# Last key tile of the chunked-attention value product: one 256-column matmul into the neighbouring PSUM bank, joined on ScalarE and VectorE

A Trainium2 kernel in raw Bass, reviewed for correctness before it was run.

## The reference

~~~python
import jax, jax.numpy as jnp
from jax import lax
import numpy as np
D_MODEL = 2048
BATCH = 1
SEQ = 512
DEPTH = 2
CHUNK = 64
HEAD_DIM = 64
D_MIX = D_MODEL
A_HEADS = (D_MIX // 2) // HEAD_DIM
A_WIDTH = A_HEADS * HEAD_DIM
A_LEFT_CHUNKS = 8
A_BAND = (A_LEFT_CHUNKS + 1) * CHUNK
MAX_REL_DIST = 128
B_HEADS = (D_MIX - A_WIDTH) // HEAD_DIM
B_WIDTH = B_HEADS * HEAD_DIM
B_KV_HEADS = max(1, B_HEADS // 8)
B_KV_WIDTH = B_KV_HEADS * HEAD_DIM
B_WINDOW = 128
B_BAND_CHUNKS = max(1, B_WINDOW // CHUNK)
B_BAND = B_BAND_CHUNKS * CHUNK
ROPE_THETA = 10000.0
EPS = 1e-6
NEG = -1e30
COL_SIZES = [A_WIDTH, A_WIDTH, A_WIDTH, A_WIDTH, B_WIDTH, B_KV_WIDTH, B_KV_WIDTH, B_WIDTH]
D_IN = sum(COL_SIZES)
SPLITS = [int(v) for v in np.cumsum(COL_SIZES)[:-1]]
kernel_name = "hybrid_chunked_relbias_swa_sink_gated"
def rmsnorm(x, g):
    xf = x.astype(jnp.float32)
    y = xf * lax.rsqrt(jnp.mean(xf * xf, axis=-1, keepdims=True) + EPS)
    return (y * g.astype(jnp.float32)).astype(x.dtype)
def rope_tables(s):
    inv_freq = 1.0 / (ROPE_THETA ** (jnp.arange(0, HEAD_DIM, 2, dtype=jnp.float32) / HEAD_DIM))
    ang = jnp.arange(s, dtype=jnp.float32)[:, None] * inv_freq[None, :]
    return jnp.cos(ang)[None, :, None, :], jnp.sin(ang)[None, :, None, :]
def apply_rope(x, cos, sin):
    xf = x.astype(jnp.float32)
    x1, x2 = jnp.split(xf, 2, axis=-1)
    out = jnp.concatenate([x1 * cos - x2 * sin, x2 * cos + x1 * sin], axis=-1)
    return out.astype(x.dtype)
def chunk_relbias_attention(q, k, v, rel_bias):
    b, s, h, d = q.shape
    nc = s // CHUNK
    left = A_LEFT_CHUNKS * CHUNK
    kp = jnp.pad(k, ((0, 0), (left, 0), (0, 0), (0, 0)))
    vp = jnp.pad(v, ((0, 0), (left, 0), (0, 0), (0, 0)))
    qi = jnp.arange(CHUNK)[:, None] + left
    kj = jnp.arange(A_BAND)[None, :]
    rel_idx = jnp.clip(qi - kj, -MAX_REL_DIST, MAX_REL_DIST) + MAX_REL_DIST
    bias = rel_bias.astype(jnp.float32)[:, rel_idx]
    scale = d ** -0.5
    def one_chunk(c):
        start = c * CHUNK
        qc = lax.dynamic_slice_in_dim(q, start, CHUNK, axis=1)
        kc = lax.dynamic_slice_in_dim(kp, start, A_BAND, axis=1)
        vc = lax.dynamic_slice_in_dim(vp, start, A_BAND, axis=1)
        sc = jnp.einsum('bqhd,bkhd->bhqk', qc, kc,
                        preferred_element_type=jnp.float32) * scale + bias[None]
        valid = (start - left + jnp.arange(A_BAND)) >= 0
        sc = jnp.where(valid[None, None, None, :], sc, NEG)
        p = jax.nn.softmax(sc, axis=-1)
        return jnp.einsum('bhqk,bkhd->bqhd', p.astype(v.dtype), vc)
    out = lax.map(one_chunk, jnp.arange(nc))
    return jnp.moveaxis(out, 0, 1).reshape(b, s, h, d)
def swa_sink_gqa(q, k, v, sinks):
    b, s, hq, d = q.shape
    hkv = k.shape[2]
    g = hq // hkv
    nc = s // CHUNK
    pad = B_BAND_CHUNKS - 1
    qc = q.reshape(b, nc, CHUNK, hkv, g, d)
    kc = jnp.pad(k.reshape(b, nc, CHUNK, hkv, d), ((0, 0), (pad, 0), (0, 0), (0, 0), (0, 0)))
    vc = jnp.pad(v.reshape(b, nc, CHUNK, hkv, d), ((0, 0), (pad, 0), (0, 0), (0, 0), (0, 0)))
    kb = jnp.concatenate([kc[:, i:i + nc] for i in range(B_BAND_CHUNKS)], axis=2)
    vb = jnp.concatenate([vc[:, i:i + nc] for i in range(B_BAND_CHUNKS)], axis=2)
    scale = d ** -0.5
    sc = jnp.einsum('bcqhgd,bckhd->bchgqk', qc, kb,
                    preferred_element_type=jnp.float32) * scale
    key_chunk = jnp.arange(nc)[:, None] - pad + (jnp.arange(B_BAND) // CHUNK)[None, :]
    valid = key_chunk >= 0
    sc = jnp.where(valid[None, :, None, None, None, :], sc, NEG)
    sink = sinks.astype(jnp.float32).reshape(hkv, g)[None, None, :, :, None, None]
    m = jnp.maximum(jnp.max(sc, axis=-1, keepdims=True), sink)
    e = jnp.exp(sc - m)
    p = e / (jnp.sum(e, axis=-1, keepdims=True) + jnp.exp(sink - m))
    out = jnp.einsum('bchgqk,bckhd->bcqhgd', p.astype(v.dtype), vb)
    return out.reshape(b, s, hq, d)
def hybrid_layer(x, norm_g, w_in, rel_bias, sinks, w_out, cos, sin):
    b, s, _ = x.shape
    h = rmsnorm(x, norm_g)
    proj = jnp.einsum('bsd,de->bse', h, w_in)
    aq, ak, av, ag, bq, bk, bv, bg = jnp.split(proj, SPLITS, axis=-1)
    ya = chunk_relbias_attention(aq.reshape(b, s, A_HEADS, HEAD_DIM),
                                 ak.reshape(b, s, A_HEADS, HEAD_DIM),
                                 av.reshape(b, s, A_HEADS, HEAD_DIM), rel_bias)
    ya = ya.reshape(b, s, A_WIDTH) * jax.nn.silu(ag)
    qb = apply_rope(bq.reshape(b, s, B_HEADS, HEAD_DIM), cos, sin)
    kb = apply_rope(bk.reshape(b, s, B_KV_HEADS, HEAD_DIM), cos, sin)
    yb = swa_sink_gqa(qb, kb, bv.reshape(b, s, B_KV_HEADS, HEAD_DIM), sinks)
    yb = yb.reshape(b, s, B_WIDTH) * jax.nn.silu(bg)
    y = jnp.einsum('bse,ed->bsd', jnp.concatenate([ya, yb], axis=-1), w_out)
    return x + y
def setup_inputs(seed: int = 0) -> dict:
    key = jax.random.key(seed)
    ks = jax.random.split(key, 8)
    x = jax.random.normal(ks[0], (BATCH, SEQ, D_MODEL), jnp.float32)
    norm_g = 1.0 + 0.02 * jax.random.normal(ks[1], (DEPTH, D_MODEL), jnp.float32)
    w_in = jax.random.normal(ks[2], (DEPTH, D_MODEL, D_IN), jnp.float32) * (D_MODEL ** -0.5)
    a_rel_bias = 0.1 * jax.random.normal(ks[3], (DEPTH, A_HEADS, 2 * MAX_REL_DIST + 1), jnp.float32)
    b_sinks = 0.5 * jax.random.normal(ks[4], (DEPTH, B_HEADS), jnp.float32)
    w_out = jax.random.normal(ks[5], (DEPTH, D_MIX, D_MODEL), jnp.float32) * (D_MIX ** -0.5)
    final_norm_g = 1.0 + 0.02 * jax.random.normal(ks[6], (D_MODEL,), jnp.float32)
    return {"x": x, "norm_g": norm_g, "w_in": w_in, "a_rel_bias": a_rel_bias,
            "b_sinks": b_sinks, "w_out": w_out, "final_norm_g": final_norm_g}
def reference(x, norm_g, w_in, a_rel_bias, b_sinks, w_out, final_norm_g):
    cos, sin = rope_tables(x.shape[1])
    for l in range(DEPTH):
        x = hybrid_layer(x, norm_g[l], w_in[l], a_rel_bias[l], b_sinks[l], w_out[l], cos, sin)
    return rmsnorm(x, final_norm_g)
_drawn_inputs = setup_inputs
def setup_inputs(seed=0):
    import zlib
    import numpy as np
    out = dict(_drawn_inputs(seed))
    spreads = {}
    factors = {'norm_g': 8.0, 'a_rel_bias': 8.0, 'b_sinks': 8.0, 'final_norm_g': 2.79}
    for name, (base, spread) in spreads.items():
        noise = np.random.default_rng([zlib.crc32(name.encode()), seed]).standard_normal(out[name].shape)
        drawn = base * np.exp(spread * noise) if base else spread * noise
        out[name] = __import__('jax').numpy.asarray(drawn.astype(out[name].dtype))
    for name, factor in factors.items():
        out[name] = (out[name] * factor).astype(out[name].dtype)
    return out
~~~

## The kernel before

This version passed the check below.

Parts that the change does not touch are left out, as marked.

~~~python
from contextlib import ExitStack
import numpy as np
import concourse.bass as bass
from concourse import mybir
F32 = mybir.dt.float32
F32R = mybir.dt.float32r
ALU = mybir.AluOpType
ACT = mybir.ActivationFunctionType
P = 128
SEQ = 512
D_MODEL = 2048
DEPTH = 2
HEAD_DIM = 64
CHUNK = 64
A_WIDTH = 1024
B_WIDTH = 1024
KV_WIDTH = 128
REL = 257
EPS = 1e-6
ROPE_THETA = 10000.0
SCALE = HEAD_DIM ** -0.5
NEG = -1e30
LOWEST = 3.0e38
KT = D_MODEL // P
QT = SEQ // P
PAIRS = A_WIDTH // P
PTS = 4
KC = KT // PTS
A_SLOTS = 4 * PAIRS
IN_TILES = (4 * A_WIDTH + 2 * B_WIDTH + 2 * KV_WIDTH) // P
OUT_TILES = D_MODEL // P
TILES = IN_TILES + OUT_TILES
E_A = 8
UNITS_B = PAIRS // 2
E_B = 4
STEPS_B = UNITS_B * E_B
E_LAYER = PAIRS * E_A + STEPS_B
V_LAYER = PAIRS + 1
ROPES = PAIRS + 1
ROWS_IN, ROWS_OUT = PTS - 1, 3
ROWS_LAYER = ROWS_IN + ROWS_OUT
SUM_FIRST = 2
SUM_END = (OUT_TILES // 2, OUT_TILES // 2 - 1)
SUM_K = 5
CHUNKS = (("s", 0), ("s", 1), ("s", 2), ("s", 3), ("s", 4), ("p", 0), ("p", 1), ("p", 2))
BLOCKS = 7 * P
PLAIN = 4 * P
N_PLAIN = KT // 2 - SUM_K
SUM_PLACES = 3
SUM_TURNS = tuple(len(range(p, SUM_K, SUM_PLACES)) for p in range(SUM_PLACES))
PLAIN_FIRST = (SUM_PLACES * BLOCKS, SUM_PLACES * BLOCKS + PLAIN, SUM_PLACES * BLOCKS - PLAIN)
W11, W12, S3, W22, S1, S2, S4 = range(7)
PV_A = (6, 11)
TURN_A = tuple(range(2, 2 + E_A))
SCORES_B = (2, 5, 8, 11, 15, 18, 21, 24, 28, 31, 34, 37, 41, 44, 47, 50)
TURN_AT = 3
VALUES_AT = 5
TILES_B = (("q", 2), ("q", 3), ("g", 0), ("q", 4), ("q", 5), ("g", 1), ("q", 6), ("q", 7),
           ("g", 2), ("g", 3), ("g", 4), ("g", 5), ("g", 6), ("g", 7))
POINTS_B = PTS * len(TILES_B)
Q_AT = (12, 24, 38)
GATED_AT = (16, 25, 37, 41, 45, 49, 55, 57)
N_SET = 4
WARM = 17
X_TILES = (1, 1, 2, 2, 2, 4, 4)
X_FIRST = tuple(sum(X_TILES[:c]) for c in range(len(X_TILES)))
EXT = 640
PT_STEP = 384
PT_A = 1664
Q_B = 2048
ARENA = SEQ * 2 + 2 * PT_A
N_CONST = 6
def trunk(nc, xT, w, rb, sinks, gains, cos, sin, eye, flip, ext, xs, out):
    with ExitStack() as ctx:
        def sb(name, shape, dt=F32):
            return ctx.enter_context(nc.sbuf_tensor(name, shape, dt))
        def bank(name):
            return ctx.enter_context(nc.psum_tensor(name, [P, SEQ], F32))
        def sem(name):
            return ctx.enter_context(nc.semaphore(name))
        with nc.sbuf_tensor("strips_tables", [P, 4, SEQ], F32) as strips_tables:
# ... lines 82 to 106 left out
        scrap = sb("scrap", [P, 2])
        nmax = sb("nmax", [P, 2, 4])
        psum_e = sb("psum_e", [P, 2, 4])
        sink_e = sb("sink_e", [P, 2, 4])
        denom = sb("denom", [P, 2, 4])
        rden = sb("rden", [P, 2, 4])
        t_q, t_k, t_sw, t_ot, t_gate, t_graw, t_cos = (temp[:, i, :] for i in range(7))
        t_v = t_q
        res = [t_q, t_k]
        sq = [t_sw, t_ot]
        acc = [t_graw, t_gate]
        ext_sb = temp[0:2 * PAIRS * DEPTH, 0:2, :].rearrange("p a b -> p (a b)")[:, 0:EXT]
        a_v = v_st[:, 0:1024].rearrange("p (t c) -> p t c", t=QT)
        v_own = v_st[:, 0:1024].rearrange("p (g t c) -> p g t c", g=2, t=QT)
        v_shift = v_st[:, 1024:2048].rearrange("p (g t c) -> p g t c", g=2, t=QT)
        q_st = arena[:, 0:2 * SEQ].rearrange("p (h c) -> p h c", h=2)
        pt_hi = arena[:, 2 * SEQ:2 * SEQ + PT_A]
        pt_lo = arena[:, 2 * SEQ + PT_A:2 * SEQ + 2 * PT_A]
        q_b = arena[:, 0:Q_B].rearrange("p (r n h c) -> p r n h c", r=2, n=SEQ // CHUNK, h=2)
        pt_b = [arena[:, Q_B + part * 2 * SEQ:Q_B + (part + 1) * 2 * SEQ].rearrange("p (b c) -> p b c", b=2)
                for part in range(2)]
        k_hi2, k_lo2 = k_st[:, 0, :, :], k_st[:, 1, :, :]
        ps_proj = [bank("ps_proj0"), bank("ps_proj1")]
        ps_s2 = ctx.enter_context(nc.psum_tensor("ps_s", [P, 2, SEQ], F32))
        ps_s = [ps_s2[:, 0, :], ps_s2[:, 1, :]]
        ps_t = [bank("ps_t0"), bank("ps_t1")]
        ps_o = [bank("ps_o0"), bank("ps_o1")]
        const_in = sem("const_in")
        gains_in = sem("gains_in")
        const_set = sem("const_set")
        rb_in = sem("rb_in")
        ext_made = sem("ext_made")
        ext_out = sem("ext_out")
        x_in = [sem(f"x_in{c}") for c in range(len(X_TILES))]
        w_in = [sem("w_in0"), sem("w_in1")]
        w_first = [[sem(f"w_first{n}_{c}") for c in range(PTS - 1)] + [w_in[n % 2]] for n in range(3)]
        w_hi_second = sem("w_hi_second")
# ... lines 144 to 171 left out
        rope_cos = sem("rope_cos")
        rope_done = sem("rope_done")
        v_turned = sem("v_turned")
        v_hi_done = sem("v_hi_done")
        v_done = sem("v_done")
        strips_in = sem("strips_in")
        s_done = sem("s_done")
        biased = sem("biased")
        low_biased = sem("low_biased")
        exp_done = sem("exp_done")
        den_done = sem("den_done")
        rden_done = sem("rden_done")
        normed = sem("normed")
        turned = sem("turned")
        pt_hi_done = sem("pt_hi_done")
        pt_done = sem("pt_done")
        o_done = sem("o_done")
        o_half = sem("o_half")
        o_sum = sem("o_sum")
        y_done = sem("y_done")
        y_hi_done = sem("y_hi_done")
        y_lo_done = sem("y_lo_done")
        res_in = [sem("res_in0"), sem("res_in1")]
        s_low = sem("s_low")
        sink_copied = sem("sink_copied")
        out_made = sem("out_made")
        half_done = sem("half_done")
        sum_in = [sem(f"sum_in{i}") for i in range(SUM_PLACES)]
        plain_in = [sem(f"plain_in{i}") for i in range(N_PLAIN)]
        strips_set = sem("strips_set")
        tables_in = sem("tables_in")
        w_summed = sem("w_summed")
        multiplied = sem("multiplied")
        y_summed = sem("y_summed")
        y_sum_hi = sem("y_sum_hi")
        y_sum_lo = sem("y_sum_lo")
        p1_copied = sem("p1_copied")
# ... lines 209 to 269 left out
        LAST = DEPTH - 1
        LAST_O = tile0(LAST) + IN_TILES
        LAST_PAIR = OUT_TILES - 2
        WIDE = ((0, 2), (2, 4), (6, 4), (10, 4))
# ... lines 274 to 288 left out
        def block_of(buf, n, b):
            first = n % SUM_PLACES * BLOCKS + b * P
            return buf[:, first:first + P]
        def y_sum(part, j):
            i, r = divmod(j, 2)
            if i == 4:
# ... lines 295 to 312 left out
        def _(sp):
# ... lines 314 to 316 left out
            def load_strips(L, a):
# ... lines 318 to 321 left out
                sp.dma_start(strips[64:P, :, 0:SEQ - CHUNK], end).then_inc(strips_in, 16)
            def swap(L, r, tile, src):
                sp.wait_ge(proj_free, tile + 1)
                carry_wait(sp)
                if r:
# ... lines 327 to 405 left out
            with sp.Fori(0, DEPTH) as L:
                T = tile0(L)
# ... lines 408 to 452 left out
        def _(pe):
# ... lines 454 to 477 left out
            def turn_v(v):
                pe.wait_ge(proj_free, v)
                for t in range(QT):
                    mm = pe.transpose(ps_o[0][:, t * P:(t + 1) * P], t_v[:, t * P:(t + 1) * P], eye_sb[:, :])
                mm.then_inc(v_turned, 1)
            def scores_a(g, v, e0, e):
                h, i = divmod(e, QT)
                if e == 0:
                    pe.wait_ge(q_done, g + 1)
                    pe.wait_ge(k_done, v + 1)
                if e >= 2:
                    pe.wait_ge(biased, e0 + (e - 1))
                n = (i + 1) * P
                dst = ps_s[e % 2][:, 0:n]
                qs = q_st[:, h, i * P:(i + 1) * P]
                if i == 0:
                    both = ps_s[e % 2][:, 0:2 * P].rearrange("p (w c) -> p w c", w=2)
                    pe.matmul(both, qs, k_st[:, :, h, 0:P], start=True, stop=True).then_inc(s_done, 1)
                    return
                pe.matmul(dst, qs, k_hi2[:, h, 0:n], start=True, stop=False)
                pe.matmul(dst, qs, k_lo2[:, h, 0:n], start=False, stop=True).then_inc(s_done, 1)
            def turn_a(e0, e):
                i = e % QT
                pe.wait_ge(normed, e0 + (e + 1))
                if e >= 2:
                    pe.wait_ge(pt_done, e0 + (e - 1))
                for kt in range(i + 1):
                    mm = pe.transpose(ps_t[e % 2][:, kt * P:(kt + 1) * P], probs[:, e % 2, kt * P:(kt + 1) * P],
                                      flip_sb[:, :])
                mm.then_inc(turned, 1)
            def values_a(v, e0, h):
                if h == 0:
                    pe.wait_ge(v_done, v + 1)
                pe.wait_ge(pt_done, e0 + (h + 1) * QT)
                for kt in range(QT):
                    for part in (pt_hi, pt_lo):
                        mm = pe.matmul(ps_o[h][:, kt * P:SEQ], a_v[:, kt, h * P:(h + 1) * P],
                                       part[:, kt * (PT_STEP + P):kt * PT_STEP + SEQ],
                                       start=(kt == 0 and part is pt_hi), stop=(kt == QT - 1 and part is pt_lo))
                mm.then_inc(o_done, 1)
            def scores_b(L, n):
                D = n // E_B
                if n % E_B == 0:
                    pe.wait_ge(q_done, pair_b(L, 2 * D + 2))
                if n == 0:
                    pe.wait_ge(k_done, L * V_LAYER + V_LAYER)
                pe.wait_ge(biased, step_b(L, n))
                for j, c, keys in blocks(n):
                    for r in range(2):
                        dst = ps_s[j][:, r * 256:(r + 1) * 256].rearrange("p (w c) -> p w c", w=2)[:, :, 0:keys]
                        mm = pe.matmul(dst, q_b[:, r, c, :, :].rearrange("p h c -> p (h c)"),
                                       k_st[:, :, D // 2, (c + 1) * CHUNK - keys:(c + 1) * CHUNK], start=True, stop=True,
                                       skip_group_check=True)
                mm.then_inc(s_done, 1)
            def turn_b(L, n):
                pe.wait_ge(normed, step_b(L, n) + 1)
                pe.wait_ge(pt_done, step_b(L, n) - 1)
                for j, c, keys in blocks(n):
                    for r in range(2):
                        c0 = j * 256 + r * P
                        mm = pe.transpose(ps_t[n % 2][:, c0:c0 + P], probs[:, n % 2, c0:c0 + P], eye_sb[:, :])
                mm.then_inc(turned, 1)
            def values_b(L, n):
                kv = n // E_B // 2
                if n == 0:
                    pe.wait_ge(v_done, L * V_LAYER + V_LAYER)
                else:
                    pe.wait_ge(o_sum, out_b(L, n) - 1)
                pe.wait_ge(pt_done, step_b(L, n) + 1)
                for j, c, keys in blocks(n):
                    v = v_own if c % 2 or c == 0 else v_shift
                    for part in range(2):
                        mm = pe.matmul(ps_o[n % 2][:, j * 256:(j + 1) * 256], v[:, kv, c // 2, :],
                                       pt_b[part][:, n % 2, j * 256:(j + 1) * 256], start=part == 0, stop=part == 1,
                                       skip_group_check=True)
                mm.then_inc(o_done, 1)
            def attend(att, p):
                g, v, e0 = att
                if p in PV_A:
                    values_a(v, e0, PV_A.index(p))
                if p in TURN_A:
                    turn_a(e0, TURN_A.index(p))
                if p < E_A:
                    scores_a(g, v, e0, p)
            def attend_b(L, point):
                for n in at_point(point, VALUES_AT):
                    values_b(L, n)
                for n in at_point(point, TURN_AT):
                    turn_b(L, n)
                for n in at_point(point, 0):
                    scores_b(L, n)
            def unit(T, att):
                for s in range(4):
                    wait_bank(T, s)
                    for pt in range(PTS):
                        p = s * PTS + pt
                        attend(att, p)
                        if p == 1:
                            turn_v(T)
                        project(T, s, pt)
            def phase_b(L, T):
                B = T + (A_SLOTS + 4)
# ... lines 580 to 678 left out
            for L in range(DEPTH):
                T = tile0(L)
# ... lines 681 to 696 left out
                O = T + IN_TILES
# ... lines 698 to 723 left out
        def _(act):
            def copy(dst, src, scale=1.0):
                return nc.scalar.activation(dst, src, ACT.Copy, scale=scale)
            def split_w(T, s, c, freed=None):
# ... lines 728 to 731 left out
                elif c == 0 or freed is not None:
                    act.wait_ge(proj_done, T + s)
                copy(w_hi[:, s % 2, chunk(c)], w_raw[:, s % 2, chunk(c)]).then_inc(w_hi_done, 1)
            def hi_v_a(v):
                act.wait_ge(v_turned, v + 1)
                copy(v_st[:, 0:1024].rearrange("p (t r c) -> p t r c", t=QT, c=64)[:, :, 0::3, :],
                     ps_o[0][:, :].rearrange("p (t r c) -> p t r c", t=QT, c=64)).then_inc(v_hi_done, 1)
            def hi_v_b(v):
                act.wait_ge(v_turned, v + 1)
                src = ps_o[0][:, :].rearrange("p (t g c) -> p g t c", t=QT, g=2)
                copy(v_own[:, :, :, 0:64], src)
                copy(v_shift[64:P, :, 1:QT, 0:64], src[0:64, :, 1:QT, :])
                copy(v_shift[0:64, :, 1:QT, 0:64], src[64:P, :, 0:QT - 1, :]).then_inc(v_hi_done, 1)
            def hi_q(src_ready, g):
                src_ready()
# ... lines 747 to 758 left out
            def hi_k(src_ready):
# ... lines 760 to 763 left out
                last.then_inc(k_hi_done, 1)
            def hi_p(g, e0, e):
                if e == QT:
                    act.wait_ge(o_done, g * 2 + 1)
                act.wait_ge(turned, e0 + (e + 1))
                dst, src = turned_views(pt_hi, ps_t[e % 2], e)
                copy(dst, src).then_inc(pt_hi_done, 1)
            def hi_p_b(L, n):
                act.wait_ge(turned, step_b(L, n) + 1)
                for keys, cols in turned_b(n):
                    last = copy(pt_b[0][0:keys, n % 2, cols], ps_t[n % 2][0:keys, cols])
                last.then_inc(pt_hi_done, 1)
            def softmax_a(e0, e, other):
                n = (e % QT + 1) * P
                row = probs[:, e % 2, 0:n]
                act.wait_ge(biased, e0 + (e + 1))
                nc.scalar.activation(row, row, ACT.Exp, bias=nmax[:, e % 2, 0:1], scale=-1.0,
                                     accum_out=psum_e[:, e % 2, 0:1]).then_inc(exp_done, 1)
                other()
                act.wait_ge(rden_done, e0 + (e + 1))
                copy(row, row, scale=rden[:, e % 2, 0:1]).then_inc(normed, 1)
            def softmax_b(L, n, other):
                act.wait_ge(s_done, step_b(L, n) + 1)
                for dst, src in low_scores(n):
                    last = copy(dst, src)
                last.then_inc(s_low, 1)
                other()
                act.wait_ge(biased, step_b(L, n) + 1)
                for j, c, keys in blocks(n):
                    for r in range(2):
                        b = j * 2 + r
                        row = probs[:, n % 2, b * P:b * P + keys]
                        nc.scalar.activation(row, row, ACT.Exp, bias=nmax[:, n % 2, b:b + 1], scale=-1.0,
                                             accum_out=psum_e[:, n % 2, b:b + 1])
                for r in range(2):
                    last = nc.scalar.activation(sink_e[:, n % 2, r::2], nmax[:, n % 2, r::2], ACT.Exp,
                                                bias=psink_now[:, r:r + 1])
                last.then_inc(exp_done, 1)
            def half_out(g, h):
                act.wait_ge(o_done, g * 2 + (h + 1))
                copy(t_ot[64 * h:64 * h + 64, :], ps_o[h][64 - 64 * h:128 - 64 * h, :]).then_inc(o_half, 1)
            def half_out_b(L, n):
                act.wait_ge(o_done, out_b(L, n) + 1)
                for h in range(2):
                    last = copy(t_halves(n, slice(64 * h, 64 * h + 64)), out_cols(n, slice(64 - 64 * h, P - 64 * h), h))
                last.then_inc(o_half, 1)
            def gate(tile, dst):
                act.wait_ge(proj_free, tile + 1)
                nc.scalar.activation(dst, t_graw, ACT.Tanh).then_inc(tanh_done, 1)
            def attend(att, p, other=lambda: None):
                g, v, e0 = att
                if p in TURN_A:
                    hi_p(g, e0, TURN_A.index(p))
                if p in PV_A:
                    half_out(g, PV_A.index(p))
                if p < E_A:
                    softmax_a(e0, p, other)
                else:
                    other()
            def attend_b(L, point, other=lambda: None):
                for n in at_point(point, VALUES_AT):
                    half_out_b(L, n)
# ... lines 826 to 828 left out
                for n in scores:
                    softmax_b(L, n, other)
                if not scores:
                    other()
            def square(L, j, half, par):
                act.wait_ge(x_ready, L * KT + (j + 1))
                act.wait_ge(acc_done[par], L * (KT // 2 - par) + half)
                nc.scalar.activation(sq[par], xy_tile(j), ACT.Square).then_inc(sq_done, 1)
            def hi_y_sums(L, first, last):
                for n in range(first, last):
                    act.wait_ge(y_summed, (L * SUM_K + n + 1) * 4)
                    for j in (2 * n, 2 * n + 1):
                        copy(y_sum(0, j), xy[:, j, :]).then_inc(y_sum_hi, 1)
            def hi_place(l, o, i):
                kind, n = CHUNKS[i]
# ... lines 844 to 851 left out
                elif i in (3, 4, 7):
                    act.wait_ge(multiplied, nth(l, o) * 7 + {3: 1, 4: 2, 7: 3}[i])
                copy(hi_f[:, place(i)], raw_f[:, place(i)]).then_inc(w_hi_done, 1)
            def out_sums(l):
                hi_y_sums(l, 3, 4)
# ... lines 857 to 860 left out
                for o in range(SUM_FIRST, SUM_END[l]):
# ... lines 862 to 870 left out
                    act.wait_ge(multiplied, nth(l, o) * 7 + 5)
                    copy(w1[:, 0:SEQ // 2], sum_banks(o)[1][0][:, 0:SEQ // 2]).then_inc(p1_copied, 1)
                    if o + 1 < SUM_END[l]:
                        hi_place(l, o + 1, 1)
                n = tile0(l) + IN_TILES + 2 * SUM_END[l]
                act.wait_ge(w_in[0], n * 8 + 16)
                for c in range(PTS):
                    copy(w_hi[:, 0, chunk(c)], w_raw[:, 0, chunk(c)]).then_inc(w_hi_done, 1)
            def unit(T, L, att, nxt):
                for s in range(4):
# ... lines 881 to 919 left out
            def split_first(n, c, whole):
                act.wait_ge(w_first[n][c], whole if c == PTS - 1 else 16)
                copy(w_hi[:, n % 2, chunk(c)], w_raw[:, n % 2, chunk(c)]).then_inc(w_hi_done, 1)
            def squares_first(js):
                for j in js:
# ... lines 925 to 933 left out
            for L in range(DEPTH):
                T = tile0(L)
                load_table(1)
                for c in range(PTS):
# ... lines 938 to 943 left out
                    for k in range(c * KC, (c + 1) * KC):
                        if L < 1:
                            if k in X_FIRST:
                                act.wait_ge(x_in[X_FIRST.index(k)], 16)
                                act.sem_inc(x_ready, X_TILES[X_FIRST.index(k)])
                        act.wait_ge(x_ready, L * KT + (k + 1))
# ... lines 950 to 953 left out
                    if L > 0 and c == 0:
                        act.wait_ge(w_in[1], 8 * TILES + 16)
                        act.wait_ge(proj_done, T + 1)
                    copy(w_hi[:, 1, chunk(c)], w_raw[:, 1, chunk(c)]).then_inc(w_hi_second, 1)
                    if L < 1:
                        squares_first((c * KC + 1, c * KC + 3))
# ... lines 960 to 984 left out
                O = T + IN_TILES
                rows = (rows_done, L * ROWS_LAYER + (PTS - 1))
                parts = (part_done, L * (PTS - 1))
                def hi_y(k):
# ... lines 989 to 992 left out
                    if k in (0, KT - 2, KT - 1):
                        act.wait_ge(y_done, pair_b(L, PAIRS - 1) + {0: -1, KT - 2: 0, KT - 1: 1}[k])
                    copy(act_hi[:, k, :], xy[:, k, :]).then_inc(y_hi_done, 1)
                def hi_ys(first, last):
                    for k in range(first, last):
# ... lines 998 to 1056 left out
        def _(dve):
# ... lines 1058 to 1099 left out
            def lo_v_b(v):
# ... lines 1101 to 1105 left out
                low(v_shift[0:64, :, 1:QT, 64:P], src[64:P, :, 0:QT - 1, :], hi[64:P, :, 0:QT - 1, :]).then_inc(v_done, 1)
            def bias_a(v, i0, e0, e):
                v2 = i0 * 2
                n = (e % QT + 1) * P
                if e == 0:
                    dve.wait_ge(strips_in, i0 * 32 + 32)
                dve.wait_ge(s_done, e0 + (e + 1))
                carry_wait(dve)
                bias = strips[:, e // QT, SEQ - n:SEQ]
                if e % QT == 0:
                    low_part = probs[:, e % 2, P:2 * P]
                    nc.vector.tensor_tensor(low_part, ps_s[e % 2][:, P:2 * P], bias, ALU.add).then_inc(low_biased, 1)
                    dve.wait_ge(low_biased, v2 + (e // QT + 1))
                    carry_wait(dve)
# ... lines 1120 to 1124 left out
            def bias_b(L, n):
# ... lines 1126 to 1136 left out
                last.then_inc(biased, 1)
            def invert(e0, e):
                dve.wait_ge(exp_done, e0 + (e + 1))
                nc.vector.reciprocal(rden[:, e % 2, 0:1], psum_e[:, e % 2, 0:1]).then_inc(rden_done, 1)
            def normalise_b(L, n):
                dve.wait_ge(exp_done, step_b(L, n) + 1)
                nc.vector.tensor_tensor(denom[:, n % 2, :], psum_e[:, n % 2, :], sink_e[:, n % 2, :],
                                        ALU.add).then_inc(den_done, 1)
                dve.wait_ge(den_done, L * STEPS_B + (n + 1))
                nc.vector.reciprocal(rden[:, n % 2, :], denom[:, n % 2, :]).then_inc(rden_done, 1)
                dve.wait_ge(rden_done, step_b(L, n) + 1)
                for j0, nj, keys in runs(n):
                    rows = probs[:, n % 2, j0 * 256:(j0 + nj) * 256].rearrange("p (b c) -> p b c", c=P)[:, :, 0:keys]
                    first = rden[:, n % 2, j0 * 2:(j0 + nj) * 2]
                    inverse = bass.AP(tensor=first.tensor, offset=first.offset,
                                      ap=[list(first.ap[0]), [1, nj * 2], [0, keys]])
                    last = nc.vector.tensor_tensor(rows, rows, inverse, ALU.mult)
                last.then_inc(normed, 1)
            def lo_p(e0, e):
                dve.wait_ge(pt_hi_done, e0 + (e + 1))
                dst, src = turned_views(pt_lo, ps_t[e % 2], e)
                hi, _ = turned_views(pt_hi.bitcast(F32), ps_t[e % 2], e)
                low(dst, src, hi).then_inc(pt_done, 1)
            def lo_p_b(L, n):
                dve.wait_ge(pt_hi_done, step_b(L, n) + 1)
                if n % E_B == 0:
                    for part in range(2):
                        nc.vector.memset(pt_b[part][CHUNK:P, n % 2, 0:256].bitcast(F32), 0.0)
                for keys, cols in turned_b(n):
                    last = low(pt_b[1][0:keys, n % 2, cols], ps_t[n % 2][0:keys, cols],
                               pt_b[0][0:keys, n % 2, cols].bitcast(F32))
                last.then_inc(pt_done, 1)
            def sum_halves_b(L, n):
                dve.wait_ge(o_half, out_b(L, n) + 1)
                D, e = divmod(n, E_B)
                for h in range(2):
                    rows = slice(64 * h, 64 * h + 64)
                    y = xy[rows, PAIRS + 2 * D:PAIRS + 2 * D + 2, e * P:(e + 1) * P].rearrange("p r (j c) -> p r j c", j=2)
                    last = nc.vector.tensor_tensor(y, out_cols(n, rows, h), t_halves(n, rows), ALU.add)
                last.then_inc(o_sum, 1)
            def sum_halves(g, h, tile):
                dve.wait_ge(o_half, g * 2 + (h + 1))
                rows = slice(64 * h, 64 * h + 64)
                nc.vector.tensor_tensor(xy_rows(rows, tile), ps_o[h][rows, :], t_ot[rows, :],
                                        ALU.add).then_inc(o_sum, 1)
            def xy_rows(rows, j):
                if isinstance(j, int):
                    return xy[rows, j, :]
                return xy[rows, bass.ds(j, 1), :].rearrange("p o s -> p (o s)")
            def gated(g, tile):
                dve.wait_ge(o_sum, g * 2 + 2)
                dve.wait_ge(gate_done, g + 1)
                nc.vector.tensor_tensor(xy_tile(tile), xy_tile(tile), t_gate, ALU.mult).then_inc(y_done, 1)
            def gated_b(L, b):
                dve.wait_ge(o_sum, out_b(L, b // 2 * E_B + E_B))
                dve.wait_ge(gate_done, pair_b(L, b) + 1)
                nc.vector.tensor_tensor(xy_tile(PAIRS + b), xy_tile(PAIRS + b), t_gate, ALU.mult).then_inc(y_done, 1)
            def gate(g):
                dve.wait_ge(tanh_done, g + 1)
                nc.vector.scalar_tensor_tensor(out=t_gate, in0=t_gate, scalar=1.0, in1=t_graw, op0=ALU.add,
                                               op1=ALU.mult).then_inc(gate_done, 1)
            def take_sinks(L, D):
                col = L * PAIRS + 2 * D
                nc.vector.tensor_copy(nsink_now[:, :], nsink[:, bass.ds(col, 2)]).then_inc(sink_copied, 1)
                nc.vector.tensor_copy(psink_now[:, :], psink[:, bass.ds(col, 2)]).then_inc(sink_copied, 1)
                dve.wait_ge(sink_copied, col + 2)
            def attend(att, p, L, ab, tile, other=lambda: None):
                g, v, e0 = att
                if p < E_A:
                    bias_a(v, L * PAIRS + ab, e0, p)
                if p in TURN_A:
                    lo_p(e0, TURN_A.index(p))
                if p in PV_A:
                    h = PV_A.index(p)
                    sum_halves(g, h, tile)
                    if h == 1:
                        gated(g, tile)
                other()
                if p < E_A:
                    invert(e0, p)
            def attend_b(L, point):
                for n in at_point(point, 1):
                    normalise_b(L, n)
                for n in at_point(point, VALUES_AT):
                    sum_halves_b(L, n)
                for n in at_point(point, TURN_AT):
                    lo_p_b(L, n)
                for n in at_point(point, 0):
                    bias_b(L, n)
            def duties(T, L, p, nxt):
                kind, g, v = nxt
                if p == PTS and kind == "a":
                    take(T, 0, t_graw, 0.5)
                if kind == "a_first":
                    if p == 12:
                        dve.wait_ge(ext_out, 16)
                        take(T, 0, t_graw, 0.5, ps=ps_t[0])
                        take(T, 1, t_q, ps=ps_o[1])
                        take(T, 2, t_k, ps=ps_o[0])
                    if p == 13:
                        lo_q(g)
# ... lines 1238 to 1247 left out
                if kind == "b":
# ... lines 1249 to 1256 left out
                    if p == 13:
                        lo_q_b(L, 0, t_q)
            def unit(T, L, att, ab, nxt):
                for s in range(4):
                    for pt in range(PTS):
# ... lines 1262 to 1270 left out
            def phase_b(L, T, points, split):
                B = T + (A_SLOTS + 4)
# ... lines 1273 to 1320 left out
            def sum_w(l, o, n):
                done = (nth(l, o) * SUM_K + n) * 4
                dve.wait_ge(sum_in[n % SUM_PLACES], (nth(l, o) * SUM_TURNS[n % SUM_PLACES] + n // SUM_PLACES + 1) * 16)
                b = [block_of(raw_f, n, i) for i in range(7)]
                nc.vector.tensor_tensor(b[S1], b[S3], b[W22], ALU.add).then_inc(w_summed, 1)
                dve.wait_ge(w_summed, done + 1)
                nc.vector.tensor_tensor(b[S2], b[S1], b[W11], ALU.subtract).then_inc(w_summed, 1)
# ... lines 1328 to 1333 left out
            def sum_of_products(l, o):
                (p1, p6), (p5, p7) = (left_right(b) for b in sum_banks(o)[1])
                done = nth(l, o) * 6
                dve.wait_ge(p1_copied, nth(l, o) + 1)
                nc.vector.tensor_tensor(u_sum, p6, w1[:, 0:SEQ // 2], ALU.add).then_inc(p_summed, 1)
                dve.wait_ge(p_summed, done + 1)
                nc.vector.tensor_tensor(w2[:, 0:SEQ // 2], p7, u_sum, ALU.add).then_inc(p_summed, 1)
                nc.vector.tensor_tensor(w1[:, SEQ // 2:SEQ], p5, u_sum, ALU.add).then_inc(p_summed, 1)
                dve.wait_ge(p_summed, done + 2)
                nc.vector.tensor_tensor(w2[:, SEQ // 2:SEQ], p5, w2[:, 0:SEQ // 2], ALU.add).then_inc(p_summed, 1)
                for s, rows in enumerate((w1, w2)):
                    dve.wait_ge(p_summed, done + 3 + s)
                    dve.wait_ge(res_in[s], (l * (OUT_TILES // 2) + o + 1) * 16)
                    nc.vector.tensor_tensor(rows, rows, res[s], ALU.add).then_inc(p_summed, 1)
            def add_products(l, o):
                dve.wait_ge(proj_done, tile0(l) + IN_TILES + 2 * o + 3)
                for s, rows in enumerate((w1, w2)):
                    dve.wait_ge(p_summed, nth(l, o) * 6 + 5 + s)
                    nc.vector.tensor_tensor(xy[:, 2 * o + s, :], sum_banks(o)[0][s][:, :], rows, ALU.add).then_inc(x_ready, 1)
                dve.wait_ge(x_ready, (l + 1) * KT + 2 * o + 2)
                dve.sem_inc(proj_free, 2)
            def out_sums(l):
                O = tile0(l) + IN_TILES
# ... lines 1357 to 1393 left out
            def presum_squares(L):
                dve.wait_ge(acc_done[0], L * (KT // 2) + KT // 2)
                dve.wait_ge(acc_done[1], L * (KT // 2 - 1) + (KT // 2 - 1))
                nc.vector.tensor_tensor(acc[1], acc[1], acc[0], ALU.add).then_inc(presum, 1)
                dve.wait_ge(sq_done, L * KT + KT)
                dve.wait_ge(presum, L * 2 + 1)
                nc.vector.tensor_tensor(acc[1], acc[1], sq[1], ALU.add).then_inc(presum, 1)
            def sums_first(js):
                for j in js:
                    sum_odd(0, j, j // 2, sq_first(j), sq_first_count(j))
            def sums_even_first(js):
                for j in js:
# ... lines 1406 to 1408 left out
                    else:
                        dve.wait_ge(acc_done[0], j // 2)
                        nc.vector.tensor_tensor(acc[0], acc[0], sq_first(j), ALU.add).then_inc(acc_done[0], 1)
            def sum_odd(L, j, half, src=sq[1], count=None):
                dve.wait_ge(sq_done, L * KT + (j + 1) if count is None else count)
                if isinstance(half, int) and half == 0:
                    nc.vector.tensor_copy(acc[1], src).then_inc(acc_done[1], 1)
                else:
                    dve.wait_ge(acc_done[1], L * (KT // 2 - 1) + half)
                    nc.vector.tensor_tensor(acc[1], acc[1], src, ALU.add).then_inc(acc_done[1], 1)
            def invert_root(L):
                dve.wait_ge(sqrt_done, L + 1)
# ... lines 1421 to 1429 left out
            for L in range(DEPTH):
                T = tile0(L)
# ... lines 1432 to 1485 left out
                O = T + IN_TILES
# ... lines 1487 to 1529 left out
            def residual_half(h, s):
                dve.wait_ge(half_done, h * 2 + s + 1)
                dve.wait_ge(res_in[s], DEPTH * (OUT_TILES // 2) * 16)
                nc.vector.tensor_tensor(xy[:, LAST_PAIR + s, tokens(h)], half_bank(h, s)[:, tokens(h)], res[s][:, tokens(h)],
                                        ALU.add).then_inc(half_ready, 1)
            def root_half(h):
                dve.wait_ge(sqrt_done, DEPTH + h + 1)
# ... lines 1537 to 1558 left out
            dve.wait_ge(acc_done[1], DEPTH * (KT // 2 - 1) + KT // 2 - 1)
            nc.vector.tensor_tensor(acc[1], acc[1], acc[0], ALU.add).then_inc(presum, 1)
            residual_half(0, 0)
            residual_half(0, 1)
# ... lines 1563 to 1572 left out
        def _(pool):
            def sum_even(L, j, half, src=sq[0], count=None):
                pool.wait_ge(sq_done, L * KT + (j + 1) if count is None else count)
                if isinstance(half, int) and half == 0:
                    carry_wait(pool)
                    nc.gpsimd.tensor_copy(acc[0], src).then_inc(acc_done[0], 1)
                else:
                    pool.wait_ge(acc_done[0], L * (KT // 2) + half)
                    nc.gpsimd.tensor_tensor(acc[0], acc[0], src, ALU.add).then_inc(acc_done[0], 1)
            def rope(n, src, L, i):
                r = L * ROPES + i
# ... lines 1584 to 1589 left out
                pool.wait_ge(rope_cos, r * 2 + 2)
                nc.gpsimd.tensor_tensor(src, t_cos, t_sw, ALU.add).then_inc(rope_done, 1)
            pool.wait_ge(ext_made, 1)
            pool.dma_start(ext, ext_sb[:, :]).then_inc(ext_out, 16)
            pool.wait_ge(const_in, 16 * N_CONST)
            with pool.Fori(0, DEPTH) as L:
                B = tile0(L) + A_SLOTS
# ... lines 1597 to 1626 left out
def kernel(**inputs):
# ... lines 1628 to 1654 left out
    args = [nc.dram_tensor(name, a.shape, mybir.dt.from_np(a.dtype), kind="ExternalInput").ap()
            for name, a in arrays.items()]
    ext = nc.dram_tensor("ext", (DEPTH * 2 * PAIRS, EXT), F32, kind="Internal").ap()
    xs = nc.dram_tensor("xs", (D_MODEL, SEQ), F32, kind="Internal").ap()
    out = nc.dram_tensor("out", (P, 2, KT, SEQ // 2), F32, kind="ExternalOutput").ap()
# ... lines 1660 to 1663 left out
~~~

## The change

In the A-side attention, the last key tile touches only the last 128 query columns, so its high and low probability parts each cost a short matmul. The change streams both parts through one 256-column matmul, using the strided view `pt_last`, into the first half of the other head's output bank. ScalarE copies that result to `o_last`, an unused half of `probs` slot 1. VectorE then joins the two parts and the two value halves into the last 128 columns of the output tile, with a new semaphore `o_join` ordering the steps.

~~~diff
--- before.py
+++ after.py
@@ -121,8 +121,10 @@
         v_shift = v_st[:, 1024:2048].rearrange("p (g t c) -> p g t c", g=2, t=QT)
         q_st = arena[:, 0:2 * SEQ].rearrange("p (h c) -> p h c", h=2)
         pt_hi = arena[:, 2 * SEQ:2 * SEQ + PT_A]
         pt_lo = arena[:, 2 * SEQ + PT_A:2 * SEQ + 2 * PT_A]
+        pt_last = arena[:, 2 * SEQ:2 * SEQ + 2 * PT_A].rearrange("p (w c) -> p w c", w=2)[:, :, PT_A - P:PT_A]
+        o_last = probs[:, 1, SEQ // 2:SEQ]
         q_b = arena[:, 0:Q_B].rearrange("p (r n h c) -> p r n h c", r=2, n=SEQ // CHUNK, h=2)
         pt_b = [arena[:, Q_B + part * 2 * SEQ:Q_B + (part + 1) * 2 * SEQ].rearrange("p (b c) -> p b c", b=2)
                 for part in range(2)]
         k_hi2, k_lo2 = k_st[:, 0, :, :], k_st[:, 1, :, :]
@@ -186,8 +188,9 @@
         pt_hi_done = sem("pt_hi_done")
         pt_done = sem("pt_done")
         o_done = sem("o_done")
         o_half = sem("o_half")
+        o_join = sem("o_join")
         o_sum = sem("o_sum")
         y_done = sem("y_done")
         y_hi_done = sem("y_hi_done")
         y_lo_done = sem("y_lo_done")
@@ -504,18 +507,21 @@
                 for kt in range(i + 1):
                     mm = pe.transpose(ps_t[e % 2][:, kt * P:(kt + 1) * P], probs[:, e % 2, kt * P:(kt + 1) * P],
                                       flip_sb[:, :])
                 mm.then_inc(turned, 1)
-            def values_a(v, e0, h):
+            def values_a(g, v, e0, h):
                 if h == 0:
                     pe.wait_ge(v_done, v + 1)
+                else:
+                    pe.wait_ge(o_sum, g * 2 + 1)
                 pe.wait_ge(pt_done, e0 + (h + 1) * QT)
-                for kt in range(QT):
+                for kt in range(QT - 1):
                     for part in (pt_hi, pt_lo):
-                        mm = pe.matmul(ps_o[h][:, kt * P:SEQ], a_v[:, kt, h * P:(h + 1) * P],
-                                       part[:, kt * (PT_STEP + P):kt * PT_STEP + SEQ],
-                                       start=(kt == 0 and part is pt_hi), stop=(kt == QT - 1 and part is pt_lo))
-                mm.then_inc(o_done, 1)
+                        pe.matmul(ps_o[h][:, kt * P:SEQ], a_v[:, kt, h * P:(h + 1) * P],
+                                  part[:, kt * (PT_STEP + P):kt * PT_STEP + SEQ],
+                                  start=(kt == 0 and part is pt_hi), stop=(kt == QT - 2 and part is pt_lo))
+                pe.matmul(ps_o[1 - h][:, 0:2 * P].rearrange("p (w c) -> p w c", w=2), a_v[:, QT - 1, h * P:(h + 1) * P],
+                          pt_last, start=True, stop=True).then_inc(o_done, 1)
             def scores_b(L, n):
                 D = n // E_B
                 if n % E_B == 0:
                     pe.wait_ge(q_done, pair_b(L, 2 * D + 2))
@@ -553,9 +559,9 @@
                 mm.then_inc(o_done, 1)
             def attend(att, p):
                 g, v, e0 = att
                 if p in PV_A:
-                    values_a(v, e0, PV_A.index(p))
+                    values_a(g, v, e0, PV_A.index(p))
                 if p in TURN_A:
                     turn_a(e0, TURN_A.index(p))
                 if p < E_A:
                     scores_a(g, v, e0, p)
@@ -800,9 +806,10 @@
                                                 bias=psink_now[:, r:r + 1])
                 last.then_inc(exp_done, 1)
             def half_out(g, h):
                 act.wait_ge(o_done, g * 2 + (h + 1))
-                copy(t_ot[64 * h:64 * h + 64, :], ps_o[h][64 - 64 * h:128 - 64 * h, :]).then_inc(o_half, 1)
+                copy(t_ot[64 * h:64 * h + 64, :], ps_o[h][64 - 64 * h:128 - 64 * h, :])
+                copy(o_last, ps_o[1 - h][:, 0:2 * P]).then_inc(o_half, 1)
             def half_out_b(L, n):
                 act.wait_ge(o_done, out_b(L, n) + 1)
                 for h in range(2):
                     last = copy(t_halves(n, slice(64 * h, 64 * h + 64)), out_cols(n, slice(64 - 64 * h, P - 64 * h), h))
@@ -1173,13 +1180,18 @@
                     rows = slice(64 * h, 64 * h + 64)
                     y = xy[rows, PAIRS + 2 * D:PAIRS + 2 * D + 2, e * P:(e + 1) * P].rearrange("p r (j c) -> p r j c", j=2)
                     last = nc.vector.tensor_tensor(y, out_cols(n, rows, h), t_halves(n, rows), ALU.add)
                 last.then_inc(o_sum, 1)
-            def sum_halves(g, h, tile):
+            def sum_halves(g, h, tile, k):
                 dve.wait_ge(o_half, g * 2 + (h + 1))
-                rows = slice(64 * h, 64 * h + 64)
-                nc.vector.tensor_tensor(xy_rows(rows, tile), ps_o[h][rows, :], t_ot[rows, :],
-                                        ALU.add).then_inc(o_sum, 1)
+                rows, other = slice(64 * h, 64 * h + 64), slice(64 - 64 * h, 128 - 64 * h)
+                nc.vector.tensor_tensor(o_last[:, 0:P], o_last[:, 0:P], o_last[:, P:2 * P], ALU.add).then_inc(o_join, 1)
+                nc.vector.tensor_tensor(xy_rows(rows, tile), ps_o[h][rows, :], t_ot[rows, :], ALU.add).then_inc(o_join, 1)
+                y = xy_rows(rows, tile)[:, SEQ - P:SEQ]
+                dve.wait_ge(o_join, (k + h) * 3 + 2)
+                nc.vector.tensor_tensor(y, y, o_last[rows, 0:P], ALU.add).then_inc(o_join, 1)
+                dve.wait_ge(o_join, (k + h) * 3 + 3)
+                nc.vector.tensor_tensor(y, y, o_last[other, 0:P], ALU.add).then_inc(o_sum, 1)
             def xy_rows(rows, j):
                 if isinstance(j, int):
                     return xy[rows, j, :]
                 return xy[rows, bass.ds(j, 1), :].rearrange("p o s -> p (o s)")
@@ -1207,9 +1219,9 @@
                 if p in TURN_A:
                     lo_p(e0, TURN_A.index(p))
                 if p in PV_A:
                     h = PV_A.index(p)
-                    sum_halves(g, h, tile)
+                    sum_halves(g, h, tile, (L * PAIRS + ab) * 2)
                     if h == 1:
                         gated(g, tile)
                 other()
                 if p < E_A:
~~~

## The check

The check is the build for the chip, then a run in the instruction-level simulator with its race detector on. The run must end, and the outputs must be finite and agree with the reference within bounds. The ways it can end:

A. it passes
B. a data race: two accesses to the same memory (SBUF, PSUM or DRAM) that nothing orders, a PSUM bank conflict among them
C. a semaphore race: a wait that different increments can meet, or an increment or clear that is not ordered with a wait and can change what the wait sees
D. deadlock or hang: instructions wait on each other for ever, whether the build finds the cycle, the simulator stops, or the run times out
E. NaN or inf turns up in an output or on the way
F. wrong values: finite, but they differ from the reference by more than the check allows
G. a read of memory that was never written or still holds another tile's data, or an access out of bounds
H. the build refuses the kernel: no space, an operand or instruction that the hardware rules do not allow, or a check of the builder such as low-precision accumulation
I. the chip stops the program with an error

## The review, before the run

**Layout of the new matmul: safe.** Key tile 3 occupies columns 3·512 = 1536 to 3·384+512 = 1664 of `pt_hi` and `pt_lo`. `PT_A - P:PT_A` is the same range. `pt_last` is `[P, 2, 128]`, matching the rearranged output. The three remaining tiles cover output columns 0:512, 128:512 and 256:512, so 384:512 lacks only tile 3, which `SEQ - P:SEQ` adds back.

**PSUM banks: safe.**
- For h=0 the extra write goes to `ps_o[1]`. After a layer's first pair, its last VectorE reader is the previous pair's `sum_halves`. `gated` waits on that, and `pt_done` from later VectorE work gates PE.
- For h=1, PE waits `o_sum, g * 2 + 1`. That follows ScalarE's copy of `ps_o[1][:, 0:256]` and both reads of `ps_o[0]`.
- The next `turn_v` writes `ps_o[0]`. It waits `proj_free`, which VectorE raises after it has waited `o_half` for h=1.
- The accumulation group closes at tile 2. The side matmul is its own start/stop group in another bank.

**`o_last` reuse: safe, with one same-engine dependence.** It is `probs[:, 1, 256:512]`, used in the A-side attention only by e=3 and e=7.
- PE turns e=3 at point 5. The h=0 copy waits `o_done` from point 6.
- e=5 uses only columns 0:256.
- VectorE overwrites the range for e=7 at point 7, after its own reads at point 6. No semaphore covers this write-after-read for the last add.
- e=7 is turned at point 9, before the h=1 copy behind point 11.

**Counts: safe.** Each `sum_halves` call gives three `o_join` increments. The call index is `(L * PAIRS + ab) * 2 + h`, so the waits at 3·index+2 and 3·index+3 are exact. `o_half`, `o_sum` and `o_done` still rise once per half.

**Deadlock: none found.** PE at point 11 needs VectorE's point 6, which needs ScalarE's point 6, which needs PE's point 6.

**Numerics: safe.** All four hi/lo products are still summed in fp32.

**Operands of the VectorE adds: the least trusted place.** The last add is `nc.vector.tensor_tensor(y, y, o_last[other, 0:P], ALU.add)`.
- `y` is a slice of `xy` at `rows = 64h:64h+64`. `o_last` is a slice of `probs` at `other = 64-64h:128-64h`. Both tensors are in SBUF.
- For h=0 the inputs start at partitions 0 and 64. For h=1 they start at 64 and 0.
- The Trainium skill's VectorE page says the compiler back end compares the start partitions of a `tensor_tensor`'s SBUF inputs and refuses the instruction (NCC_IBIR297) when they differ.
- It also describes a possible chip hang when two SBUF inputs start in different quadrants and a later VectorE instruction follows with no wait. For h=0, VectorE goes on to `other()` and `invert` without waiting on this add.

The earlier code never shows this form. Its `sum_halves` adds `ps_o[h][rows, :]` from PSUM to `t_ot[rows, :]`, after ScalarE has moved the other 64 partitions across in its one-input copy. The new `copy(o_last, ps_o[1 - h][:, 0:2 * P])` moves nothing between partitions, so the crossing falls on a two-input VectorE instruction. The preceding add with `o_last[rows, 0:P]` is aligned and legal.

No line closes this suspicion. If the build let the operand pair through, the rest would probably produce right values. A repair would have ScalarE copy the `other` rows into `rows` before the add, as it does for `t_ot`.

Chances: A 20%, B 5%, C 1%, D 4%, E 1%, F 2%, G 1%, H 64%, I 2%.

Forecast: H

## The result

The version failed with a data race.

~~~text
RaceCondition: Serialization hazard (Vector (DVE) instruction with SBUF inputs in different quadrants then Vector (DVE) read through the second SBUF read interface): the earlier instruction is DVE instruction #111 and engine DVE is only synchronized with DVE instructions through #110 when the current instruction issues; the earlier instruction's two SBUF tensor inputs start in different quadrants (groups of 32 partitions), the current one has two SBUF tensor inputs or may run in a two-port perf mode (trn2: and reads a quadrant of the earlier one's second input), and the engine does not wait until it is empty before any instruction after the earlier one, the current one included: it can hang.
Earlier instruction:
I-9346 : DVE TensorTensor wait:S[o_join]>=R[DVE_tmp_9343] out=[dt.float32@xy_set:R[DVE_tmp_9341][[8192, 64], [1, 128]]] in=[dt.float32@xy_set:R[DVE_tmp_9341][[8192, 64], [1, 128]], dt.float32@probs_set+66304:[[1024, 64], [1, 128]]] op=AluOpType.add  update:S[o_sum]++1
Current instruction:
I-9350 : DVE TensorTensor wait:S[w_hi_done]>=R[DVE_tmp_9347] out=[dt.float32r@w_lo_set+1024:[[4096, 128], [1, 512]]] in=[dt.float32@w_raw_set+1024:[[4096, 128], [1, 512]], dt.float32@w_hi_set+1024:[[4096, 128], [1, 512]]] op=AluOpType.subtract  update:S[w_lo_done]++1
~~~

## The repair

A later version passed the same check. Against the failing version:

~~~diff
--- before.py
+++ after.py
@@ -117,19 +117,18 @@
         acc = [t_graw, t_gate]
         ext_sb = temp[0:2 * PAIRS * DEPTH, 0:2, :].rearrange("p a b -> p (a b)")[:, 0:EXT]
         a_v = v_st[:, 0:1024].rearrange("p (t c) -> p t c", t=QT)
         v_own = v_st[:, 0:1024].rearrange("p (g t c) -> p g t c", g=2, t=QT)
         v_shift = v_st[:, 1024:2048].rearrange("p (g t c) -> p g t c", g=2, t=QT)
         q_st = arena[:, 0:2 * SEQ].rearrange("p (h c) -> p h c", h=2)
         pt_hi = arena[:, 2 * SEQ:2 * SEQ + PT_A]
         pt_lo = arena[:, 2 * SEQ + PT_A:2 * SEQ + 2 * PT_A]
         pt_last = arena[:, 2 * SEQ:2 * SEQ + 2 * PT_A].rearrange("p (w c) -> p w c", w=2)[:, :, PT_A - P:PT_A]
-        o_last = probs[:, 1, SEQ // 2:SEQ]
         q_b = arena[:, 0:Q_B].rearrange("p (r n h c) -> p r n h c", r=2, n=SEQ // CHUNK, h=2)
         pt_b = [arena[:, Q_B + part * 2 * SEQ:Q_B + (part + 1) * 2 * SEQ].rearrange("p (b c) -> p b c", b=2)
                 for part in range(2)]
         k_hi2, k_lo2 = k_st[:, 0, :, :], k_st[:, 1, :, :]
         ps_proj = [bank("ps_proj0"), bank("ps_proj1")]
         ps_s2 = ctx.enter_context(nc.psum_tensor("ps_s", [P, 2, SEQ], F32))
         ps_s = [ps_s2[:, 0, :], ps_s2[:, 1, :]]
         ps_t = [bank("ps_t0"), bank("ps_t1")]
         ps_o = [bank("ps_o0"), bank("ps_o1")]
@@ -801,20 +800,19 @@
                         row = probs[:, n % 2, b * P:b * P + keys]
                         nc.scalar.activation(row, row, ACT.Exp, bias=nmax[:, n % 2, b:b + 1], scale=-1.0,
                                              accum_out=psum_e[:, n % 2, b:b + 1])
                 for r in range(2):
                     last = nc.scalar.activation(sink_e[:, n % 2, r::2], nmax[:, n % 2, r::2], ACT.Exp,
                                                 bias=psink_now[:, r:r + 1])
                 last.then_inc(exp_done, 1)
             def half_out(g, h):
                 act.wait_ge(o_done, g * 2 + (h + 1))
-                copy(t_ot[64 * h:64 * h + 64, :], ps_o[h][64 - 64 * h:128 - 64 * h, :])
-                copy(o_last, ps_o[1 - h][:, 0:2 * P]).then_inc(o_half, 1)
+                copy(t_ot[64 * h:64 * h + 64, :], ps_o[h][64 - 64 * h:128 - 64 * h, :]).then_inc(o_half, 1)
             def half_out_b(L, n):
                 act.wait_ge(o_done, out_b(L, n) + 1)
                 for h in range(2):
                     last = copy(t_halves(n, slice(64 * h, 64 * h + 64)), out_cols(n, slice(64 - 64 * h, P - 64 * h), h))
                 last.then_inc(o_half, 1)
             def gate(tile, dst):
                 act.wait_ge(proj_free, tile + 1)
                 nc.scalar.activation(dst, t_graw, ACT.Tanh).then_inc(tanh_done, 1)
             def attend(att, p, other=lambda: None):
@@ -1178,25 +1176,24 @@
                 D, e = divmod(n, E_B)
                 for h in range(2):
                     rows = slice(64 * h, 64 * h + 64)
                     y = xy[rows, PAIRS + 2 * D:PAIRS + 2 * D + 2, e * P:(e + 1) * P].rearrange("p r (j c) -> p r j c", j=2)
                     last = nc.vector.tensor_tensor(y, out_cols(n, rows, h), t_halves(n, rows), ALU.add)
                 last.then_inc(o_sum, 1)
             def sum_halves(g, h, tile, k):
                 dve.wait_ge(o_half, g * 2 + (h + 1))
                 rows, other = slice(64 * h, 64 * h + 64), slice(64 - 64 * h, 128 - 64 * h)
-                nc.vector.tensor_tensor(o_last[:, 0:P], o_last[:, 0:P], o_last[:, P:2 * P], ALU.add).then_inc(o_join, 1)
                 nc.vector.tensor_tensor(xy_rows(rows, tile), ps_o[h][rows, :], t_ot[rows, :], ALU.add).then_inc(o_join, 1)
                 y = xy_rows(rows, tile)[:, SEQ - P:SEQ]
-                dve.wait_ge(o_join, (k + h) * 3 + 2)
-                nc.vector.tensor_tensor(y, y, o_last[rows, 0:P], ALU.add).then_inc(o_join, 1)
-                dve.wait_ge(o_join, (k + h) * 3 + 3)
-                nc.vector.tensor_tensor(y, y, o_last[other, 0:P], ALU.add).then_inc(o_sum, 1)
+                parts = [ps_o[1 - h][half, w * P:(w + 1) * P] for half in (rows, other) for w in range(2)]
+                for n, part in enumerate(parts):
+                    dve.wait_ge(o_join, (k + h) * 4 + (n + 1))
+                    nc.vector.tensor_tensor(y, part, y, ALU.add).then_inc(o_join if n < 3 else o_sum, 1)
             def xy_rows(rows, j):
                 if isinstance(j, int):
                     return xy[rows, j, :]
                 return xy[rows, bass.ds(j, 1), :].rearrange("p o s -> p (o s)")
             def gated(g, tile):
                 dve.wait_ge(o_sum, g * 2 + 2)
                 dve.wait_ge(gate_done, g + 1)
                 nc.vector.tensor_tensor(xy_tile(tile), xy_tile(tile), t_gate, ALU.mult).then_inc(y_done, 1)
             def gated_b(L, b):
~~~

## Which parts matter

Each of these was run through the same check:

- only the part of the repair at lines 810 to 811 (from `copy(t_ot[64 * h:64 * h + 64, :], ps_o[h][64 - 64 * h:128 - 64 * h, :]`) of the failing version: failed with a data race, as before
- only the part of the repair at lines 1187 to 1193 (from `nc.vector.tensor_tensor(o_last[:, 0:P], o_last[:, 0:P], o_last[:, P:2 `) of the failing version: passed the check

## Why

The fault is the last add of the new `sum_halves`: `nc.vector.tensor_tensor(y, y, o_last[other, 0:P], ALU.add).then_inc(o_sum, 1)`. Both inputs lie in SBUF. `y` is a slice of `xy` at `rows`, and `o_last[other, 0:P]` is a slice of `probs` at the opposite 64 partitions.

The tool's operands identify the half. The second input is `probs_set+66304` with a row of 1024 elements. 66304 = 64·1024 + 768, which is partition 64, and column 768 = 512 + 256, the start of `o_last`. So `other` starts at 64 and h is 0. `y` then starts at partition 0, quadrant 0, and the second input starts at partition 64, quadrant 2. The add increments `o_sum`, as `update:S[o_sum]++1` shows.

The semaphores leave this add open. Before it, `dve.wait_ge(o_join, (k + h) * 3 + 3)` covers the preceding add, which the message counts as through `#110`. The last add is `#111`. At h = 0 nothing makes VectorE wait for its `o_sum` before the later instruction in the message. `gated`, which waits `o_sum, g * 2 + 2`, is called only at h = 1. PE's new wait on `o_sum` orders PE, not VectorE.

VectorE then issues a subtract of `w_hi_set` from `w_raw_set` that waits only on `w_hi_done`, which says nothing about the add. Its second SBUF input covers 128 partitions from partition 0, hence also the quadrants at 64–127 that the earlier add's second input used. That is the pair in the message.

By the model on the VectorE page of the Trainium skill, an instruction is held until earlier ones finish if its start quadrants differ from the last ones. The add's first SBUF input and its output start in quadrant 0, and so do the subtract's inputs and output. It is therefore not held. At h = 1 the add is followed by the `gated` wait, so h = 0 is the exposed case.

The part runs decide the repair. The change at lines 1187 to 1193 alone passed. It drops the three `o_last` adds and reads the side product straight from PSUM: `parts = [ps_o[1 - h][half, w * P:(w + 1) * P] ...]`, then `nc.vector.tensor_tensor(y, part, y, ALU.add)`. Each add now has one SBUF input, so no pair of SBUF inputs can start in different quadrants. This removes the hazard itself rather than silencing the check.

The counts agree. A call gives one `o_join` from the first add and three from the loop, so four, matching `(k + h) * 4 + (n + 1)`. The fourth loop add gives `o_sum`.

The change at lines 810 to 811, which deletes the copy into `o_last`, failed with the data race as before. It is a clean-up once `o_last` has no reader, and so is the deleted definition of `o_last`. The add with `o_last[rows, 0:P]` starts both inputs in the same quadrant and is not the fault.

Not settled: why the operand pair was not refused at the build, and whether a VectorE wait on `o_sum` after the add would also satisfy the check (not run).

## On a chip

Yes, it can do harm: the VectorE page of the Trainium skill gives this pair on trn2 as one that can hang, and the tool message says "it can hang". The same page says the compiler back end refuses a `tensor_tensor` whose SBUF inputs differ in start partition, so such a kernel might not reach the chip; no run above was on a chip.

## The review in hindsight

The review named the exact line, the partitions 0 and 64 for h = 0, the hang described for such a pair, and that VectorE goes on "without waiting on this add". It chose H where the result is B.

The step that went wrong is "If the build let the operand pair through, the rest would probably produce right values." It considers only the values if the build passes, leaves out the race detector, and B got 5%. The check has a race detector, and the missing wait the review had just described is an ordering fault between two instructions.

Working the hazard rule through would have shown that the add is exposed at h = 0; the subtract that follows it stands in lines left out. At h = 0 the add's first input and its output start in quadrant 0, so a following VectorE instruction whose inputs and output all lie in SBUF and start in quadrant 0 is not held. A following instruction with a second SBUF input over all 128 partitions shares quadrants with the add's second input.

## What to carry to other kernels

When a change adds a two-input VectorE instruction, compare the start partitions of its SBUF inputs. If they lie in different quadrants, find the next VectorE instruction that has two SBUF inputs or may run in a two-port perf mode and, on trn2, reads a quadrant of the first one's second input; if no VectorE wait on the first one, no explicit drain and no held instruction comes after it, up to and including that later one, treat the pair as an ordering hazard as well as an operand-rule question. Taking one input from PSUM, as the repair does, leaves a single SBUF input and removes the pair.
